# A change to a kernel

A Trainium2 kernel in Tile for eight cores. Each change is traced through the code before it is run; then its result is given, and at the end why.

## The inputs

From the reference program:

~~~python
D_MODEL = 1024
BATCH = 1
SEQ = 1024
DEPTH = 2
GRID_W = 64
CTX_LEN = 256
EPS = 1e-6
ROPE_BASE = 10000.0
CONV_CH = 256
CONV_K = 31
RET_HEADS = 4
RET_DK = 64
RET_DV = 64
RET_CHUNK = 64
MLA_HEADS = 8
MLA_Q_RANK = 256
MLA_KV_RANK = 128
MLA_NOPE = 64
MLA_ROPE = 32
MLA_V = 64
D_MIX = CONV_CH + RET_HEADS * RET_DV + MLA_HEADS * MLA_V
PROJ_SIZES = (2 * CONV_CH, RET_HEADS * RET_DK, RET_HEADS * RET_DK, RET_HEADS * RET_DV, RET_HEADS * RET_DV,
              MLA_Q_RANK, MLA_KV_RANK, MLA_ROPE)
D_IN = 2 * CONV_CH + 2 * RET_HEADS * RET_DK + 2 * RET_HEADS * RET_DV + MLA_Q_RANK + MLA_KV_RANK + MLA_ROPE
D_FF = ((8 * D_MODEL // 3 + 255) // 256) * 256
ATTN_BLOCK = 128
kernel_name = "hybrid_conv_retention_mla_dit_block"
_drawn_inputs = setup_float32
def setup_float32(seed: int = 0) -> dict:
    key = jax.random.key(0)
    ks = iter(jax.random.split(key, 32))
    L = DEPTH
    def nrm(shape, scale):
        return jax.random.normal(next(ks), shape, jnp.float32) * scale
    def gain(n):
        return 1.0 + nrm((L, n), 0.02)
    base = jnp.log1p(-jnp.power(2.0, -5.0 - jnp.arange(RET_HEADS, dtype=jnp.float32)))
    return {
        "x": nrm((BATCH, SEQ, D_MODEL), 1.0),
        "c": nrm((BATCH, D_MODEL), 1.0),
        "ctx": nrm((BATCH, CTX_LEN, D_MODEL), 1.0),
        "c_ctx": nrm((D_MODEL,), 1.0),
        "mod_w": nrm((L, D_MODEL, 6 * D_MODEL), 0.5 * D_MODEL ** -0.5),
        "mod_b": nrm((L, 6 * D_MODEL), 0.02),
        "pre1_g": gain(D_MODEL),
        "post1_g": gain(D_MODEL),
        "pre2_g": gain(D_MODEL),
        "post2_g": gain(D_MODEL),
        "w_in": nrm((L, D_MODEL, D_IN), D_MODEL ** -0.5),
        "conv_w": nrm((L, CONV_K, CONV_CH), CONV_K ** -0.5),
        "conv_b": nrm((L, CONV_CH), 0.02),
        "conv_ln_g": gain(CONV_CH),
        "conv_ln_b": nrm((L, CONV_CH), 0.02),
        "ret_log_decay": base[None, None, :] * jnp.exp(nrm((L, 2, RET_HEADS), 0.1)),
        "ret_gn_g": gain(RET_HEADS * RET_DV),
        "mla_q_norm_g": gain(MLA_Q_RANK),
        "mla_w_uq": nrm((L, MLA_Q_RANK, MLA_HEADS * (MLA_NOPE + MLA_ROPE)), MLA_Q_RANK ** -0.5),
        "mla_kv_norm_g": gain(MLA_KV_RANK),
        "mla_w_ukv": nrm((L, MLA_KV_RANK, MLA_HEADS * (MLA_NOPE + MLA_V)), MLA_KV_RANK ** -0.5),
        "w_out": nrm((L, D_MIX, D_MODEL), D_MIX ** -0.5),
        "ffn_w_in": nrm((L, D_MODEL, 2 * D_FF), D_MODEL ** -0.5),
        "ffn_w_out": nrm((L, D_FF, D_MODEL), D_FF ** -0.5),
    }
def setup_float32(seed=0):
    import zlib
    import numpy as np
    out = dict(_drawn_inputs(seed))
    spreads = {}
    factors = {'pre1_g': 4.381,
     'post1_g': 6.546,
     'pre2_g': 5.027,
     'post2_g': 6.865,
     'conv_b': 5.706,
     'conv_ln_g': 35.566,
     'conv_ln_b': 36.165,
     'ret_gn_g': 8.0,
     'mla_q_norm_g': 8.0,
     'mla_kv_norm_g': 8.0}
    for name, (base, spread) in spreads.items():
        noise = np.random.default_rng([zlib.crc32(name.encode()), seed]).standard_normal(out[name].shape)
        drawn = base * np.exp(spread * noise) if base else spread * noise
        out[name] = __import__('jax').numpy.asarray(drawn.astype(out[name].dtype))
    for name, factor in factors.items():
        out[name] = (out[name] * factor).astype(out[name].dtype)
    return out
def setup_inputs():
    return {k: jnp.asarray(v).astype(jnp.bfloat16) for k, v in setup_float32(0).items()}
~~~

## The kernel

This version passes the check below. Parts that the changes do not touch are left out, as marked.

~~~python
import numpy as np
import concourse.bass as bass
import concourse.tile as tile
from concourse import mybir
F32 = mybir.dt.float32
F16 = mybir.dt.float16
BF = mybir.dt.bfloat16
ALU = mybir.AluOpType
ACT = mybir.ActivationFunctionType
AX = mybir.AxisListType
PSUM = bass.MemoryType.PSUM
RG = [list(range(8))]
EIGHT = ("core_a", "core_b", "hbm")
D = 1024
NT = 160
NL = 128
FF = 2816
EPS = 1e-6
# ... lines 19 to 27 left out
def _tables():
# ... lines 29 to 32 left out
    for r in range(8):
# ... lines 34 to 45 left out
        def rope_tab(width, parts):
            f = width // 4
            inv = 10000.0 ** (-np.arange(f) / f)
# ... lines 49 to 66 left out
    ident = np.eye(128)
# ... lines 68 to 79 left out
def kernel(tc, ins, outs):
    nc = tc.nc
    V, S, G, T, Q = nc.vector, nc.scalar, nc.gpsimd, nc.tensor, nc.sync
    core_np, shared_np = _tables()
    FC = core_np.shape[2]
    core_tab = nc.inline_tensor(core_np, name="core_tab")
    shared_tab = nc.inline_tensor(shared_np, name="shared_tab")
    pid = nc.sync.partition_id()
    import contextlib
    es = contextlib.ExitStack()
# ... lines 90 to 109 stand in the diff
        c2 = cst.tile([128, 2], BF, name="c2")
# ... lines 111 to 118 stand in the diff
        xin = wk.tile([128, 1024], BF, tag="Pt", name="xin")
        Q.dma_start(xin[:], ins["x"][0])
        cin = wk.tile([32, 1024], BF, tag="Pt", name="cin")
        Q.dma_start(cin[:], ins["ctx"][0])
        sh = cst.tile([128, 384], F16, name="sh")
        S.dma_start(sh[:], shared_tab[:, :])
        ident, rot64, rot32 = sh[:, 0:128], sh[:, 128:256], sh[:, 256:384]
# ... lines 126 to 128 left out
        for n, nb in (("pre1_g", 8), ("post1_g", 8), ("pre2_g", 8), ("post2_g", 8), ("conv_b", 2), ("conv_ln_g", 2),
# ... lines 130 to 132 left out
            row += 2 * nb
        pb = cst.tile([96, 128], BF, name="pb")
        S.dma_start(pb[:], ins["mod_b"][:, :].rearrange("l (b p) -> (l b) p", p=128))
        pc = cst.tile([124, 128], BF, name="pc")
        S.dma_start(pc[:], ins["conv_w"][:, :, :].rearrange("l k (b p) -> (l k b) p", p=128))
# ... lines 138 to 145 stand in the diff
        RC, RS = ct[:, 2688:2848], ct[:, 2848:3008]
        MC, MS = ct[:, 3008:3168], ct[:, 3168:3328]
# ... lines 148 to 155 stand in the diff
            t = ps.tile([128, 1024], BF, tag="mm", name="tp")
            T.transpose(t[:, 0:n], src[0:n, :], identb[0:n, 0:n])
            o = cst.tile([128, n], F32, name=name)
            V.tensor_copy(o[:], t[:, 0:n])
# ... lines 160 to 166 left out
        MOD = cst.tile([128, 2, 48, 2], F32, name="MOD")
# ... lines 168 to 172 left out
        def gather(dst, src):
            with tc.collective(replica_groups=RG, shared_outs=[dst], sems=1) as cc:
                inc = cc.remote_dma_broadcast_einops(dst, src, remote_sem=cc.sems[0], repeat="R p f -> S p R f")
                cc.wait_inc(cc.sems[0], inc, acquire=[dst])
        mp0 = cst.tile([128, 32], F32, name="mp0")
        mg0 = cst.tile([128, 8, 32], F32, name="mg0")
        mod_part(0, 0, mp0[:])
        gather(mg0[:], mp0[:])
        xT = one.tile([128, 8, NT], F32, name="xT")
# ... lines 182 to 192 left out
        def par(n, l):
            r0, nb = off[n]
            return PT[:, r0 + l * nb:r0 + (l + 1) * nb]
        V.reduce_sum(MOD[:, 0, 0:16, :], mg0[:].rearrange("p r (b v) -> p b v r", v=2), axis=AX.X)
        V.tensor_tensor(MOD[:, 0, 0:16, :], MOD[:, 0, 0:16, :], MB[:, 0:16].unsqueeze(2).broadcast_to([128, 16, 2]), ALU.add)
        lg = cst.tile([128, 16], F32, name="lg")
        V.tensor_copy(lg[:], lgb[:])
        def scaled(n, l, f, name):
            o = cst.tile([128, off[n][1]], F32, name=name)
            V.tensor_scalar(o[:], par(n, l), f, None, ALU.mult)
# ... lines 203 to 220 stand in the diff
            Q.dma_start(wq, ins["mla_w_uq"][l].rearrange("(k p) n -> p k n", p=128))
            wkv_ = ring.tile([128, 2048], BF, tag="w", name="w")
            wkv = wkv_[:, 0:1024].rearrange("p (h e) -> p h e", h=8)
            Q.dma_start(wkv, ins["mla_w_ukv"][l].rearrange("p (h e) -> p h e", h=8))
            wq2 = wk.tile([128, 2, 768], BF, tag="wuq2", name="wuq2", bufs=1)
            wqv = wq.rearrange("p k (h e) -> p k h e", h=8)
            wk2 = wk.tile([128, 8, 64], BF, tag="wk2", name="wk2", bufs=1)
            G.tensor_copy(wk2[:], wkv[:, :, 0:64])
            for k in range(2):
                G.tensor_copy(wq2[:, k, 0:512].rearrange("p (h e) -> p h e", h=8), wqv[:, k, :, 0:64])
# ... lines 231 to 242 stand in the diff
            gather(mg1[:], mp1[:])
            V.reduce_sum(MOD[:, 0, 16:48, :], mg1[:, :, 0:64].rearrange("p r (b v) -> p b v r", v=2), axis=AX.X)
            V.reduce_sum(MOD[:, 1, :, :], mg1[:, :, 64:160].rearrange("p r (b v) -> p b v r", v=2), axis=AX.X)
            V.tensor_tensor(MOD[:, 0, 16:48, :], MOD[:, 0, 16:48, :], MB[:, 16:48].unsqueeze(2).broadcast_to([128, 32, 2]), ALU.add)
# ... lines 247 to 270 left out
        def build_diag(l):
            dg = one.tile([128, 31, 2, 128], F16, tag="dg", name="dg")
            for k in range(31):
                for b in range(2):
                    i = (l * 31 + k) * 2 + b
# ... lines 276 to 368 stand in the diff
                tr = mmt()
                trv = tr[:, 0:320].rearrange("p (b t) -> p b t", b=2)
                T.matmul(trv[:, :, 0:width], rot64, raw[:, :, 0:width], start=True, stop=True)
                a = wk.tile([128, 2, NT], F16, tag="ra", name="ra", bufs=1)
                V.tensor_tensor(a[:, :, 0:width], raw[:, :, 0:width], RC[:, 0:width].unsqueeze(1).broadcast_to([128, 2, width]), ALU.mult)
# ... lines 374 to 390 stand in the diff
                T.transpose(tt[:, 128 * b:128 * (b + 1)], vraw[:, b, 0:128], ident)
            V.tensor_copy(G2[:, 384:640], tt[:, 0:256])
            t = mmt()
# ... lines 394 to 407 left out
            else:
                G.memset(YP[:, :, 158:220], 0.0)
            G.tensor_copy(ev[:, 0, 0], YP[:, :, 15:30])
            G.tensor_copy(ev[:, 1, 0], YP[:, :, 128:143])
# ... lines 412 to 418 stand in the diff
            for b in range(2):
# ... lines 420 to 430 stand in the diff
                gemm8(tv[:, b, 0:W], win[512], 128 * b, 128, h, W)
            qT = wk.tile([128, 2, NT], F16, tag="qT", name="qT", bufs=1)
            rope64(tv[:, :, 0:W], qT[:, :, 0:W], 1.0, W)
            t = mmt()
# ... lines 435 to 461 left out
            ra = wk.tile([128, 2, NT], F16, tag="ra", name="ra", bufs=1)
            V.tensor_tensor(ra[:, :, 0:W], raw[:, :, 0:W], MC[:, 0:W].unsqueeze(1).broadcast_to([128, 2, W]), ALU.mult)
            rb = wk.tile([128, 2, NT], F16, tag="rb", name="rb", bufs=1)
# ... lines 465 to 475 stand in the diff
                GP1 = {0: coef_g(0, "post1_g", 16, "GP1_0"), 1: coef_g(1, "post1_g", 16, "GP1_1")}
# ... lines 477 to 571 stand in the diff
                V.tensor_copy(kvc[:, b], R2[:, :, 160 * b + 128:160 * b + 160])
                V.tensor_copy(kvc[:, 2 + b], R2[:, :, 320 + 32 * b:352 + 32 * b])
            kvcv = kvc[:].rearrange("p a r t -> p a (r t)")
# ... lines 575 to 580 left out
            acc = acct("ro")
            if not last:
                accc = acct("roc")
            for hd in range(4):
                p0, b = 64 * (hd % 2), hd // 2
# ... lines 586 to 588 left out
                for n in range(2):
                    t = stt_()
                    for i in range(4):
                        kb = 4 * n + i
# ... lines 593 to 607 left out
            ttv = tt[:, 0:320].rearrange("p (b t) -> p b t", b=2)
            for seg, (a, np_, c0) in enumerate(((acc, 128, 0), (None if last else accc, 32, 128))):
                if a is None:
                    continue
                av = a[0:np_, 0:256].rearrange("p (h e) -> p h e", h=4)
# ... lines 613 to 616 left out
                V.tensor_tensor(d[0:np_], av, mu[0:np_].broadcast_to([np_, 4, 64]), ALU.subtract)
                d2 = wk.tile([128, 4, 64], F32, tag="gd2", name="gd2", bufs=1)
                G.tensor_tensor(d2[0:np_], d[0:np_], d[0:np_], ALU.mult)
# ... lines 620 to 627 stand in the diff
                    T.transpose(ttv[:, b, c0:c0 + np_], yr[0:np_, 2 * b:2 * b + 2, :].rearrange("p h e -> p (h e)"), ident[0:np_, 0:np_])
            for b in range(2):
                V.scalar_tensor_tensor(mix[:, 2 + b, 0:W], ttv[:, b, 0:W], gn05[:, b:b + 1], sg[:, b, 0:W], ALU.mult, ALU.mult)
            for side in range(2):
# ... lines 632 to 636 left out
                for seg in range(1 if last else 2):
                    o0 = (0, 158)[seg] if side == 0 else (143, 205)[seg]
# ... lines 639 to 653 left out
            acc = acct()
            for b in range(2):
                T.matmul(acc[:, 0:W], onesm[:], cdh[:, b, 0:W], start=(b == 0), stop=(b == 1))
            acc2 = acct()
            for b in range(2):
# ... lines 659 to 669 stand in the diff
                th = wk.tile([128, NT], F32, tag="th2", name="th2")
                S.activation(th[:, 0:W], zt[:, 0:W], ACT.Tanh, scale=0.5, bias=lnb05[:, b:b + 1])
                V.tensor_scalar(zt[:, 0:W], zt[:, 0:W], 0.5, lnb05[:, b:b + 1], ALU.mult, ALU.add)
                V.scalar_tensor_tensor(mix[:, b, 0:W], th[:, 0:W], 1.0, zt[:, 0:W], ALU.add, ALU.mult)
            yp = wk.tile([128, 8, NT], F32, tag="yp", name="yp", bufs=1)
            acc = acct()
            for i in range(4):
                for m in range(2):
                    t = mmt()
                    gemm8(t[:, 0:W], wout[i], 128 * m, 128, mix, W)
# ... lines 680 to 686 stand in the diff
                for m in range(2):
                    t = mmt()
# ... lines 689 to 697 stand in the diff
            yp = wk.tile([128, 8, NT], F32, tag="yp", name="yp", bufs=1)
            acc = acct()
            for i in range(4):
                ws = [chunk(ins["ffn_w_out"][l, 128 * k0:128 * k1, 256 * i:256 * (i + 1)], k1 - k0, 256) for k0, k1 in ((0, 8), (8, 16), (16, 22))]
                for m in range(2):
                    t = mmt()
                    for k in range(22):
                        T.matmul(t[:, 0:W], ws[k // 8][:, k % 8, 128 * m:128 * m + 128], hid[:, k, 0:W], start=(k == 0), stop=(k == 21))
                    post(t[:, 0:W], 2 * i + m, GP2[l], yp, acc, W)
# ... lines 707 to 713 stand in the diff
        for hf in range(2):
            t = mmt()
            for i in range(4):
                T.transpose(t[:, 128 * i:128 * i + 128], xT[:, 4 * hf + i, 0:128], identf[:])
# ... lines 718 to 721 left out
~~~

## The check

Each version is built for the chip and then run in the instruction-level simulator with its race detector on. The run must end, and the outputs must be finite and agree with the reference within bounds. A version can fail by a data race, a semaphore race, a deadlock, NaN or inf, wrong values, a read of memory that it has not written, or a refusal by the build. The simulator fills memory that was never written with NaN and refuses most reads of bytes that still belong to an earlier tile. Tile gives a tile its slot at its first write; tiles of one tag take their slots in the order in which the code first writes them, while other ready work may be reordered; a deadlock over slots is found when the kernel is built.

## Change 1, to the kernel above

~~~diff
--- before.py
+++ after.py
@@ -90,20 +90,24 @@
     with es:
         P = lambda name, bufs=1, **k: es.enter_context(tc.tile_pool(name=name, bufs=bufs, **k))
         cst = P("cst")
-        ring = P("ring", 13)
+        ring = P("ring", 12)
         wk = P("wk", 2)
         one = P("one")
-        ps = P("ps", 4, space=PSUM)
+        ps = P("ps", 3, space=PSUM)
         pst = P("pst", 2, space=PSUM)
-        pacc = P("pacc", 2, space=PSUM)
+        pacc = P("pacc", 3, space=PSUM)
         def mmt(name="mm"):
             return ps.tile([128, 512], F32, tag="mm", name=name)
         def stt_(name="st"):
             return pst.tile([128, 512], F32, tag="st", name=name)
         def acct(name="acc"):
             return pacc.tile([128, 512], F32, tag="acc", name=name)
-        def chunk(src, nk, n):
+        def hold(w, gate):
+            if gate is not None:
+                G.tensor_copy(w[0:1, 0:1], gate)
+        def chunk(src, nk, n, gate=None):
             w = ring.tile([128, 2048], BF, tag="w", name="w")
+            hold(w, gate)
             wv = w[:, 0:nk * n].rearrange("p (k n) -> p k n", k=nk)
             Q.dma_start(wv, src.rearrange("(k p) n -> p k n", p=128))
             return wv
@@ -111,8 +115,9 @@
         Q.dma_start(c2[:, 0:1], ins["c"][0, :].rearrange("(p o) -> p o", o=1))
         Q.dma_start(c2[:, 1:2], ins["c_ctx"][:].rearrange("(p o) -> p o", o=1))
         mw = {}
-        def load_mod(l, g):
+        def load_mod(l, g, gate=None):
             w = ring.tile([128, 2048], BF, tag="w", name="w")
+            hold(w, gate)
             Q.dma_start(w[:], ins["mod_w"][l, :, 2048 * g:2048 * (g + 1)])
             mw[l, g] = w
         load_mod(0, 0)
@@ -138,8 +143,6 @@
         lgb = cst.tile([128, 16], BF, name="lgb")
         S.dma_start(lgb[:], ins["ret_log_decay"][:, :, :].rearrange("l d h -> (l d h)").rearrange("(o n) -> o n", o=1).broadcast_to([128, 16]))
         ct = cst.tile([128, FC], F16, name="ct")
-        Q.dma_start(ct[:], core_tab[bass.ds(pid, 1), :, :].rearrange("o p f -> (o p) f"))
-        o_ = 0
         dplus, dminus = ct[:, 0:1024], ct[:, 1024:2048]
         cf, cb = ct[:, 2048:2304], ct[:, 2304:2560]
         dcp, dcm = ct[:, 2560:2624], ct[:, 2624:2688]
@@ -148,8 +151,30 @@
         hm = ct[:, 3328:3344]
         identb = cst.tile([128, 128], BF, name="identb")
         V.tensor_copy(identb[:], ident)
-        ones = cst.tile([128, 128], BF, name="ones")
+        ones = cst.tile([128, 128], F16, name="ones")
         V.memset(ones[:], 1.0)
+        inv = {}
+        for n_ in (1024, 128, 256):
+            inv[n_] = cst.tile([128, 1], BF, name=f"inv{n_}")
+            V.memset(inv[n_][:], 1.0 / n_)
+        mhalf = cst.tile([128, 4], F32, name="mhalf")
+        V.memset(mhalf[:], -0.5)
+        PK = cst.tile([128, 1088], F16, name="PK")
+        PV = cst.tile([128, 8, 66], F16, name="PV")
+        KEc = cst.tile([128, 4, 256], F16, name="KEc")
+        KOc = cst.tile([128, 4, 256], F16, name="KOc")
+        VVc = cst.tile([128, 2, 8, 66], F16, name="VVc")
+        QE = cst.tile([128, 4, NT], F16, name="QE")
+        QO = cst.tile([128, 4, NT], F16, name="QO")
+        PKE = PK[:, 0:512].rearrange("p (j t) -> p j t", j=4)
+        PKO = PK[:, 512:1024].rearrange("p (j t) -> p j t", j=4)
+        for ke, ko in ((PKE, PKO), (KEc, KOc)):
+            G.memset(ke[96:128, :, :], 1.0)
+            G.memset(ko[0:32, :, :], 0.0)
+            G.memset(ko[0:1, :, :], 1.0)
+        G.memset(QO[0:32, :, :], 0.0)
+        G.memset(PV[:, :, 64:66], 1.0)
+        G.memset(VVc[:, :, :, 64:66], 1.0)
         onesm = cst.tile([128, 128], F16, name="onesm")
         V.memset(onesm[:], 1.0 / 256)
         def tr_params(src, n, name):
@@ -203,18 +228,24 @@
             return o
         def coef_a(l, gname, blk, name):
             o = cst.tile([128, 8, 2], F32, name=name)
-            V.tensor_scalar(o[:], MOD[:, l, blk:blk + 8, :], 1.0, 32.0, ALU.add, ALU.mult)
+            V.tensor_scalar(o[:], MOD[:, l, blk:blk + 8, :], 1.0, None, ALU.add)
             V.tensor_tensor(o[:], o[:], par(gname, l).unsqueeze(2).broadcast_to([128, 8, 2]), ALU.mult)
             return o
         def coef_g(l, gname, blk, name):
             o = cst.tile([128, 8, 2], F32, name=name)
-            V.tensor_scalar(o[:], MOD[:, l, blk:blk + 8, :], 32.0, None, ALU.mult)
-            V.tensor_tensor(o[:], o[:], par(gname, l).unsqueeze(2).broadcast_to([128, 8, 2]), ALU.mult)
+            V.tensor_tensor(o[:], MOD[:, l, blk:blk + 8, :], par(gname, l).unsqueeze(2).broadcast_to([128, 8, 2]), ALU.mult)
             return o
         A1 = {0: coef_a(0, "pre1_g", 8, "A1_0")}
         win_order = [(1792, 1952), (768, 1024), (1024, 1280), (1536, 1792), (512, 768), (0, 256), (256, 512), (1280, 1536)]
         def load_win(l):
             return {a: chunk(ins["w_in"][l, :, a:b], 8, b - a) for a, b in win_order}
+        def win_first():
+            out = {}
+            for i, (a, b) in enumerate(win_order):
+                out[a] = chunk(ins["w_in"][0, :, a:b], 8, b - a, gate=mg0[0:1, 0, 0:1] if i else None)
+                if i == 2:
+                    Q.dma_start(ct[:, 2688:FC], core_tab[bass.ds(pid, 1), :, 2688:FC].rearrange("o p f -> (o p) f"))
+            return out
         def load_uqkv(l):
             wq_ = ring.tile([128, 2048], BF, tag="w", name="w")
             wq = wq_[:, 0:1536].rearrange("p (k n) -> p k n", k=2)
@@ -231,12 +262,15 @@
                 for i in range(2):
                     G.tensor_copy(wq2[:, k, 512 + 128 * i:640 + 128 * i].rearrange("p (j e) -> p j e", j=4), wqv[:, k, i::2, 64:96])
             return wq2, wk2, wkv
-        win = load_win(0)
+        win = win_first()
         uqkv = load_uqkv(0)
-        for l, g in ((0, 1), (0, 2), (1, 0), (1, 1), (1, 2)):
-            load_mod(l, g)
         mp1 = cst.tile([128, 160], F32, name="mp1")
         mg1 = wk.tile([128, 8, 160], F32, tag="yp", name="mg1", bufs=1)
+        def load_rest(gate):
+            for i, (l, g) in enumerate(((0, 1), (0, 2), (1, 0), (1, 1), (1, 2))):
+                load_mod(l, g, gate)
+                if i == 1:
+                    Q.dma_start(ct[:, 0:2688], core_tab[bass.ds(pid, 1), :, 0:2688].rearrange("o p f -> (o p) f"))
         def mod_rest():
             for i, (l, g) in enumerate(((0, 1), (0, 2), (1, 0), (1, 1), (1, 2))):
                 mod_part(l, g, mp1[:, 32 * i:32 * (i + 1)])
@@ -276,93 +310,126 @@
                     e = G if (2 * k + b) % 2 else V
                     e.tensor_scalar(dg[:, k, b, :], ident, CW[:, i:i + 1], 0.5, ALU.mult, ALU.mult)
             return dg
-        def rstd_from(acc, n, width, name, eps_scale=None):
-            r = wk.tile([128, NT], F32, tag="rstd", name=name)
-            V.tensor_scalar(r[:, 0:width], acc[:, 0:width], float(n * EPS), None, ALU.add)
-            S.activation(r[:, 0:width], r[:, 0:width], ACT.Ln)
-            S.activation(r[:, 0:width], r[:, 0:width], ACT.Exp, scale=-0.5)
-            return r
+        def sums(acc, sq, b, nb, width, n):
+            T.matmul(acc[:, 0:1], sq[:, 0:128], inv[n][:], start=(b == 0), stop=(b == nb - 1 and width == 128))
+            if width > 128:
+                T.matmul(acc[:, 1:2], sq[:, 32:160], inv[n][:], start=False, stop=(b == nb - 1))
+        def rstd(acc, width, name, eps=EPS):
+            ne = 2 if width > 128 else 1
+            v = wk.tile([128, 2], F32, tag="rv", name=name)
+            V.tensor_scalar(v[:, 0:ne], acc[:, 0:ne], eps, None, ALU.add)
+            r = wk.tile([128, 2], F32, tag="rr", name=name)
+            G.tensor_tensor(r[:, 0:ne], v[:, 0:ne], mhalf[:, 0:ne], ALU.pow)
+            dgr = wk.tile([128, NT], F16, tag="dgr", name=name)
+            V.tensor_scalar(dgr[:, 0:128], ident, r[:, 0:1], None, ALU.mult)
+            if width > 128:
+                V.tensor_scalar(dgr[:, 128:160], ident[:, 96:128], r[:, 1:2], None, ALU.mult)
+            bt = stt_()
+            T.matmul(bt[:, 0:width], ones[:], dgr[:, 0:width], start=True, stop=True)
+            return bt
+        SEG = ((0, 128), (128, 160))
         def sumsq_x(width):
             acc = acct()
             for b in range(8):
                 sq = wk.tile([128, NT], BF, tag="sq", name="sq", bufs=3)
                 S.activation(sq[:, 0:width], xT[:, b, 0:width], ACT.Square)
-                T.matmul(acc[:, 0:width], ones[:], sq[:, 0:width], start=(b == 0), stop=(b == 7))
-            return rstd_from(acc, D, width, "rx")
+                sums(acc, sq, b, 8, width, 1024)
+            return rstd(acc, width, "rx")
         def modulated(A, l, shblk, width):
             r = sumsq_x(width)
             h = wk.tile([128, 8, NT], F16, tag="h", name="h", bufs=1)
             for b in range(8):
-                e = V if b % 2 == 0 else G
                 t = wk.tile([128, NT], F16, tag="ht", name="ht", bufs=3)
-                e.tensor_tensor(t[:, 0:width], xT[:, b, 0:width], r[:, 0:width], ALU.mult)
-                for v, (c0, c1) in enumerate(((0, 128), (128, 160))):
+                V.tensor_tensor(t[:, 0:width], xT[:, b, 0:width], r[:, 0:width], ALU.mult)
+                for v, (c0, c1) in enumerate(SEG):
                     if c1 > width:
                         continue
-                    e.tensor_scalar(h[:, b, c0:c1], t[:, c0:c1], A[:, b, v:v + 1], MOD[:, l, shblk + b, v:v + 1], ALU.mult, ALU.add)
+                    if b % 2:
+                        V.tensor_scalar(h[:, b, c0:c1], t[:, c0:c1], A[:, b, v:v + 1], MOD[:, l, shblk + b, v:v + 1], ALU.mult, ALU.add)
+                    else:
+                        S.activation(h[:, b, c0:c1], t[:, c0:c1], ACT.Identity, scale=A[:, b, v:v + 1], bias=MOD[:, l, shblk + b, v:v + 1])
             return h
         def gemm8(out, w, c0, m, h, width):
             for k in range(8):
                 T.matmul(out, w[:, k, c0:c0 + m], h[:, k, 0:width], start=(k == 0), stop=(k == 7))
+        def gemm_k(groups, h, width):
+            for k in range(8):
+                for outs_ in groups:
+                    for i, (out, w, c0) in enumerate(outs_):
+                        T.matmul(out, w[:, k, c0:c0 + 128], h[:, k, 0:width], start=(k == 0 and i == 0), stop=(k == 7 and i == len(outs_) - 1))
         def post(psum_blk, b, GP, yp, acc, width):
             sq = wk.tile([128, NT], BF, tag="sq", name="sq", bufs=3)
             S.activation(sq[:, 0:width], psum_blk, ACT.Square)
-            for v, (c0, c1) in enumerate(((0, 128), (128, 160))):
+            for v, (c0, c1) in enumerate(SEG):
                 if c1 > width:
                     continue
                 V.tensor_scalar(yp[:, b, c0:c1], psum_blk[:, c0:c1], GP[:, b, v:v + 1], None, ALU.mult)
-            T.matmul(acc[:, 0:width], ones[:], sq[:, 0:width], start=(b == 0), stop=(b == 7))
-        def residual(yp, acc, width):
-            r = rstd_from(acc, D, width, "ry")
+            sums(acc, sq, b, 8, width, 1024)
+        def residual(yp, acc, width, eps=EPS):
+            r = rstd(acc, width, "ry", eps)
+            rs = wk.tile([128, NT], F32, tag="rs", name="rs", bufs=1)
+            S.copy(rs[:, 0:width], r[:, 0:width])
             for b in range(8):
-                e = V if b % 2 == 0 else G
-                e.tensor_tensor(yp[:, b, 0:width], yp[:, b, 0:width], r[:, 0:width], ALU.mult)
+                e, rr = (G, rs) if b in (2, 4, 7) else (V, r)
+                e.tensor_tensor(yp[:, b, 0:width], yp[:, b, 0:width], rr[:, 0:width], ALU.mult)
                 e.tensor_tensor(xT[:, b, 0:width], xT[:, b, 0:width], yp[:, b, 0:width], ALU.add)
         for l in range(2):
             last = l == 1
             W = NL if last else NT
-            qg = scaled("mla_q_norm_g", l, 16.0, f"qg{l}")
-            kvg = scaled("mla_kv_norm_g", l, 128.0 ** 0.5, f"kvg{l}")
+            qg = par("mla_q_norm_g", l)
+            kvg = par("mla_kv_norm_g", l)
             gn05 = scaled("ret_gn_g", l, 0.5, f"gn05{l}")
             lnb05 = scaled("conv_ln_b", l, 0.5, f"lnb05{l}")
+            wuq, wk2, wukv = uqkv
             h = modulated(A1[l], l, 0, NT)
-            KE = one.tile([128, 4, 1280], F16, tag="KE", name="KE")
-            KO = one.tile([128, 4, 1280], F16, tag="KO", name="KO")
-            VV = one.tile([128, 10, 8, 66], F16, tag="VV", name="VV")
-            QE = one.tile([128, 4, NT], F16, tag="QE", name="QE")
-            QO = one.tile([128, 4, NT], F16, tag="QO", name="QO")
-            G.memset(KE[96:97, :, :], 1.0)
-            G.memset(KO[0:32, :, :], 0.0)
-            G.memset(KO[0:1, :, :], 1.0)
-            G.memset(VV[:, :, :, 64:66], 1.0)
-            G1 = wk.tile([128, 320], F16, tag="G1", name="G1", bufs=1)
             G2 = wk.tile([128, 760], F16, tag="G2", name="G2", bufs=1)
-            R1 = one.tile([128, 8, 320], F16, tag="R1", name="R1")
+            RK = one.tile([128, 8, 1088], F16, tag="RK", name="RK")
+            RV = one.tile([128, 8, 8, 66], F16, tag="RV", name="RV")
             R2 = one.tile([128, 8, 760], F16, tag="R2", name="R2")
             w = win[1792]
             krw = wk.tile([128, 8, 4, 32], BF, tag="krw", name="krw", bufs=1)
             G.tensor_copy(krw[:], w[:, :, 128:160].unsqueeze(2).broadcast_to([128, 8, 4, 32]))
-            t = mmt()
-            gemm8(t[:, 0:NT], w, 0, 128, h, NT)
+            krwv = krw[:].rearrange("p k j e -> p k (j e)")
+            t, tkk, tvv = mmt(), mmt(), mmt()
+            two = lambda q: q[:, 0:320].rearrange("p (b t) -> p b t", b=2)
+            tv, tkv, tvw = two(t), two(tkk), two(tvv)
+            gemm_k([[(tv[:, 0], w, 0), (tv[:, 1], krwv, 0)],
+                    [(tkv[:, 0], win[768], 0), (tkv[:, 1], win[768], 128)],
+                    [(tvw[:, 0], win[1024], 0), (tvw[:, 1], win[1024], 128)]], h, NT)
             sq = wk.tile([128, NT], BF, tag="sq", name="sq", bufs=3)
-            S.activation(sq[:], t[:, 0:NT], ACT.Square)
+            S.activation(sq[:], tv[:, 0], ACT.Square)
             acc = acct()
-            T.matmul(acc[:, 0:NT], ones[:], sq[:], start=True, stop=True)
-            t2 = mmt()
-            for k in range(8):
-                T.matmul(t2[:, 0:NT], krw[:, k, :, :], h[:, k, :], start=(k == 0), stop=(k == 7))
-            r = rstd_from(acc, 128, NT, "rckv")
-            V.scalar_tensor_tensor(G1[:, 0:160], t[:, 0:NT], kvg[:, 0:1], r[:], ALU.mult, ALU.mult)
+            sums(acc, sq, 0, 1, NT, 128)
+            r = rstd(acc, NT, "rckv")
             krr = wk.tile([128, NT], F16, tag="krr", name="krr", bufs=1)
-            S.copy(krr[:], t2[:, 0:NT])
-            t3 = mmt()
+            S.copy(krr[:], tv[:, 1])
+            t3 = acct()
             T.matmul(t3[:, 0:NT], rot32, krr[:], start=True, stop=True)
-            ta = wk.tile([128, NT], F32, tag="ta", name="ta", bufs=1)
-            V.tensor_tensor(ta[:], t2[:, 0:NT], MC, ALU.mult)
-            tb = wk.tile([128, NT], F32, tag="tb", name="tb", bufs=1)
+            ckf = wk.tile([128, NT], F32, tag="ckf", name="ckf", bufs=1)
+            V.tensor_scalar(ckf[:], tv[:, 0], kvg[:, 0:1], None, ALU.mult)
+            ckn = wk.tile([128, NT], F16, tag="ckn", name="ckn", bufs=1)
+            V.tensor_tensor(ckn[:], ckf[:], r[:, 0:NT], ALU.mult)
+            t4 = acct()
+            for j in range(4):
+                T.matmul(t4[:, 128 * j:128 * j + 128], wk2[:, 2 * j:2 * j + 2, :], ckn[:, 0:128], start=True, stop=True)
+            t5 = acct()
+            T.matmul(t5[:], ckn[:, 0:128], wukv[:, :, 64:128], start=True, stop=True)
+            ta = wk.tile([128, NT], F16, tag="ta", name="ta", bufs=1)
+            V.tensor_tensor(ta[:], krr[:], MC, ALU.mult)
+            tb = wk.tile([128, NT], F16, tag="tb", name="tb", bufs=1)
             V.tensor_tensor(tb[:], t3[:, 0:NT], MS, ALU.mult)
-            V.tensor_tensor(G1[:, 160:320], ta[:], tb[:], ALU.add)
-            gather(R1[:], G1[:])
+            kro = wk.tile([128, NT], F16, tag="kro", name="kro", bufs=1)
+            V.tensor_tensor(kro[:], ta[:], tb[:], ALU.add)
+            V.tensor_copy(PKE[64:96], kro[64:96, 0:128].unsqueeze(1).broadcast_to([32, 4, 128]))
+            V.tensor_copy(PKO[32:64], kro[32:64, 0:128].unsqueeze(1).broadcast_to([32, 4, 128]))
+            G.tensor_copy(PK[:, 1056:1088], kro[:, 128:160])
+            G.tensor_copy(PK[:, 1024:1056], ckn[:, 128:160])
+            t4v = t4[:].rearrange("p (j t) -> p j t", j=4)
+            S.copy(PKE[0:64], t4v[0:64])
+            V.tensor_copy(PKO[64:128], t4v[64:128])
+            gather(RK[:], PK[:])
+            S.copy(PV[:, :, 0:64], t5[:].rearrange("p (h e) -> p h e", h=8))
+            gather(RV[:].rearrange("p r h e -> p r (h e)"), PV[:].rearrange("p h e -> p (h e)"))
             def rope64(src, dst, scale, width):
                 raw = wk.tile([128, 2, NT], F16, tag="raw", name="raw", bufs=1)
                 S.activation(raw[:, :, 0:width], src, ACT.Copy, scale=scale)
@@ -374,17 +441,9 @@
                 b = wk.tile([128, 2, NT], F16, tag="rb", name="rb", bufs=1)
                 V.tensor_tensor(b[:, :, 0:width], trv[:, :, 0:width], RS[:, 0:width].unsqueeze(1).broadcast_to([128, 2, width]), ALU.mult)
                 V.tensor_tensor(dst, a[:, :, 0:width], b[:, :, 0:width], ALU.add)
-            t = mmt()
-            tv = t[:, 0:320].rearrange("p (b t) -> p b t", b=2)
-            for b in range(2):
-                gemm8(tv[:, b, :], win[768], 128 * b, 128, h, NT)
-            rope64(tv, G2[:, 0:320].rearrange("p (b t) -> p b t", b=2), 0.125, NT)
-            t = mmt()
-            tv = t[:, 0:320].rearrange("p (b t) -> p b t", b=2)
-            for b in range(2):
-                gemm8(tv[:, b, :], win[1024], 128 * b, 128, h, NT)
+            rope64(tkv, G2[:, 0:320].rearrange("p (b t) -> p b t", b=2), 0.125, NT)
             vraw = wk.tile([128, 2, NT], F16, tag="vraw", name="vraw", bufs=1)
-            S.copy(vraw[:], tv)
+            S.copy(vraw[:], tvw)
             G.tensor_copy(G2[:, 320:384].rearrange("p (b t) -> p b t", b=2), vraw[:, :, 128:160])
             tt = ps.tile([128, 1024], F16, tag="mm", name="tp")
             for b in range(2):
@@ -412,7 +471,6 @@
             G.tensor_copy(ev[:, 0, 1], YP[:, :, 173:188])
             G.tensor_copy(ev[:, 1, 1], YP[:, :, 190:205])
             gather(R2[:], G2[:])
-            wuq, wk2, wukv = uqkv
             t = mmt()
             tcq = t[:, 0:320].rearrange("p (b t) -> p b t", b=2)
             acc = acct()
@@ -420,11 +478,13 @@
                 gemm8(tcq[:, b, 0:W], win[1536], 128 * b, 128, h, W)
                 sq = wk.tile([128, NT], BF, tag="sq", name="sq", bufs=3)
                 S.activation(sq[:, 0:W], tcq[:, b, 0:W], ACT.Square)
-                T.matmul(acc[:, 0:W], ones[:], sq[:, 0:W], start=(b == 0), stop=(b == 1))
-            r = rstd_from(acc, 256, W, "rcq")
+                sums(acc, sq, b, 2, W, 256)
+            r = rstd(acc, W, "rcq")
             cqn = wk.tile([128, 2, NT], F16, tag="cqn", name="cqn", bufs=1)
             for b in range(2):
-                V.scalar_tensor_tensor(cqn[:, b, 0:W], tcq[:, b, 0:W], qg[:, b:b + 1], r[:, 0:W], ALU.mult, ALU.mult)
+                cqf = wk.tile([128, NT], F32, tag="cqf", name="cqf")
+                V.tensor_scalar(cqf[:, 0:W], tcq[:, b, 0:W], qg[:, b:b + 1], None, ALU.mult)
+                V.tensor_tensor(cqn[:, b, 0:W], cqf[:, 0:W], r[:, 0:W], ALU.mult)
             t = mmt()
             tv = t[:, 0:320].rearrange("p (b t) -> p b t", b=2)
             for b in range(2):
@@ -465,11 +525,11 @@
             V.tensor_tensor(rb[:, :, 0:W], tv[:, :, 0:W], MS[:, 0:W].unsqueeze(1).broadcast_to([128, 2, W]), ALU.mult)
             rq = wk.tile([128, 2, NT], F16, tag="rq", name="rq", bufs=1)
             V.tensor_tensor(rq[:, :, 0:W], ra[:, :, 0:W], rb[:, :, 0:W], ALU.add)
-            G.memset(QO[0:32, :, :], 0.0)
             for j in range(4):
                 G.tensor_copy(QE[64:96, j, 0:W], rq[32 * j:32 * j + 32, 0, 0:W])
                 G.tensor_copy(QO[32:64, j, 0:W], rq[32 * j:32 * j + 32, 1, 0:W])
             if l == 0:
+                load_rest(RK[0:1, 7, 0:1])
                 Mk = build_mask(0)
                 dg = build_diag(0)
                 mod_rest()
@@ -477,95 +537,114 @@
                 A2 = {0: coef_a(0, "pre2_g", 32, "A2_0"), 1: coef_a(1, "pre2_g", 32, "A2_1")}
                 GP2 = {0: coef_g(0, "post2_g", 40, "GP2_0"), 1: coef_g(1, "post2_g", 40, "GP2_1")}
                 A1[1] = coef_a(1, "pre1_g", 8, "A1_1")
-            wout = [chunk(ins["w_out"][l, :, 256 * i:256 * (i + 1)], 8, 256) for i in range(4)]
+            wout = [chunk(ins["w_out"][l, :, 256 * i:256 * (i + 1)], 8, 256, gate=R2[0:1, 7, 0:1]) for i in range(4)]
             ckc = wk.tile([128, 8, 32], F16, tag="ckc", name="ckc", bufs=1)
-            V.tensor_copy(ckc[:], R1[:, :, 128:160])
+            V.tensor_copy(ckc[:], RK[:, :, 1024:1056])
             ckcv = ckc[:].rearrange("p r t -> p (r t)")
-            for j in range(4):
-                wkp = wk2[:, 2 * j:2 * j + 2, :]
-                for n, (c0, c1) in enumerate(((0, 512), (512, 1024), (1024, 1280))):
-                    t = mmt()
-                    rhs = R1[:, 4 * n:4 * n + 4, 0:128] if n < 2 else ckcv
-                    T.matmul(t[:, 0:c1 - c0], wkp, rhs, start=True, stop=True)
-                    S.copy(KE[0:64, j, c0:c1], t[0:64, 0:c1 - c0])
-                    S.copy(KO[64:128, j, c0:c1], t[64:128, 0:c1 - c0])
-                for (KT, p0) in ((KE, 64), (KO, 32)):
-                    e = G if p0 == 64 else V
-                    e.tensor_copy(KT[p0:p0 + 32, j, 0:1024].rearrange("p (r t) -> p r t", r=8), R1[p0:p0 + 32, :, 160:288])
-                    e.tensor_copy(KT[p0:p0 + 32, j, 1024:1280].rearrange("p (r t) -> p r t", r=8), R1[p0:p0 + 32, :, 288:320])
-            wv = wukv[:, :, 64:128]
-            for kb in range(10):
+            V.tensor_copy(KEc[64:96].rearrange("p j (r t) -> p j r t", r=8), RK[64:96, :, 1056:1088].unsqueeze(1).broadcast_to([32, 4, 8, 32]))
+            V.tensor_copy(KOc[32:64].rearrange("p j (r t) -> p j r t", r=8), RK[32:64, :, 1056:1088].unsqueeze(1).broadcast_to([32, 4, 8, 32]))
+            for n in range(2):
                 t = mmt()
-                lhsT = R1[:, kb, 0:128] if kb < 8 else ckcv[:, 128 * (kb - 8):128 * (kb - 8) + 128]
-                T.matmul(t[:], lhsT, wv, start=True, stop=True)
-                V.tensor_copy(VV[:, kb, :, 0:64], t[:].rearrange("p (h e) -> p h e", h=8))
+                for i in range(2):
+                    T.matmul(t[:, 256 * i:256 * i + 256], wk2[:, 4 * n + 2 * i:4 * n + 2 * i + 2, :], ckcv, start=True, stop=True)
+                tq = t[:].rearrange("p (j t) -> p j t", j=2)
+                S.copy(KEc[0:64, 2 * n:2 * n + 2], tq[0:64])
+                S.copy(KOc[64:128, 2 * n:2 * n + 2], tq[64:128])
+            for kb in range(2):
+                t = mmt()
+                T.matmul(t[:], ckcv[:, 128 * kb:128 * kb + 128], wukv[:, :, 64:128], start=True, stop=True)
+                S.copy(VVc[:, kb, :, 0:64], t[:].rearrange("p (h e) -> p h e", h=8))
             mix = wk.tile([128, 8, NT], F16, tag="mix", name="mix", bufs=1)
             att = wk.tile([128, 8, 64], F16, tag="att", name="att", bufs=1)
-            attc = wk.tile([32, 8, 64], F16, tag="attc", name="attc", bufs=1)
+            attc = wk.tile([64, 4, 64], F16, tag="attc", name="attc", bufs=1)
             negm = wk.tile([128, 8], F16, tag="negm", name="negm", bufs=1)
             negc = wk.tile([128, 2], F16, tag="negc", name="negc", bufs=1)
-            for par_, (KT, QT, kr0, row0) in enumerate(((KE, QE, 96, 96), (KO, QO, 128, 0))):
-                mx = wk.tile([128, 4, 3], F32, tag="mx", name="mx")
-                for j in range(4):
-                    for n, (c0, c1) in enumerate(((0, 512), (512, 1024), (1024, 1280))):
+            mx = wk.tile([128, 8, 3], F32, tag="mx", name="mx", bufs=1)
+            accs = [acct("av0"), acct("av1")]
+            accc = None if last else acct("avc")
+            SIDE = ((KEc, QE, 96, 96, 97, 0), (KOc, QO, 128, 0, 128, 512))
+            def score_max(par_, js):
+                Kc, QT, kr0, row0, kr1, o0 = SIDE[par_]
+                for j in js:
+                    i8 = 4 * par_ + j
+                    for n in range(3):
                         t = mmt()
-                        T.matmul(t[:, 0:c1 - c0], QT[0:kr0, j, 0:128], KT[0:kr0, j, c0:c1], start=True, stop=True)
-                        V.reduce_max(mx[:, j, n:n + 1], t[:, 0:c1 - c0], axis=AX.X)
-                nm = negm[:, 4 * par_:4 * par_ + 4]
-                V.tensor_reduce(nm, mx[:], AX.X, ALU.max, negate=True)
-                if not last:
-                    t = mmt()
-                    for j in range(4):
-                        T.matmul(t[32 * j:32 * j + 32, 0:256], QT[0:kr0, j, 128:160], KT[0:kr0, j, 1024:1280], start=True, stop=True, tile_position=(0, 32 * j))
-                    V.tensor_reduce(negc[:, par_:par_ + 1], t[:, 0:256], AX.X, ALU.max, negate=True)
+                        if n < 2:
+                            rhs, nn = RK[0:kr0, 4 * n:4 * n + 4, o0 + 128 * j:o0 + 128 * j + 128], 512
+                        else:
+                            rhs, nn = Kc[0:kr0, j, :], 256
+                        T.matmul(t[:, 0:nn], QT[0:kr0, j, 0:128], rhs, start=True, stop=True)
+                        V.reduce_max(mx[:, i8, n:n + 1], t[:, 0:nn], axis=AX.X)
+                i8 = 4 * par_ + js[0]
+                nm = negm[:, i8:i8 + len(js)]
+                V.tensor_reduce(nm, mx[:, i8:i8 + len(js), :], AX.X, ALU.max, negate=True)
+                t = mmt()
+                for i in range(len(js)):
+                    T.matmul(t[row0:row0 + 1, 128 * i:128 * i + 128], nm[:, i:i + 1], ident, start=True, stop=True, tile_position=(0, row0))
+                S.copy(QT[row0:row0 + 1, js[0]:js[-1] + 1, 0:128], t[row0:row0 + 1, 0:128 * len(js)].rearrange("p (j t) -> p j t", j=len(js)))
+            def score_max_ctx(par_):
+                Kc, QT, kr0, row0, kr1, o0 = SIDE[par_]
                 t = mmt()
                 for j in range(4):
-                    T.matmul(t[row0:row0 + 1, 128 * j:128 * j + 128], nm[:, j:j + 1], ident, start=True, stop=True, tile_position=(0, row0))
-                S.copy(QT[row0:row0 + 1, :, 0:128], t[row0:row0 + 1, 0:512].rearrange("p (j t) -> p j t", j=4))
-                if not last:
-                    t = mmt()
-                    T.matmul(t[row0:row0 + 1, 0:128], negc[:, par_:par_ + 1], ident, start=True, stop=True, tile_position=(0, row0))
-                    S.copy(QT[row0:row0 + 1, :, 128:160], t[row0:row0 + 1, 0:128].rearrange("p (j t) -> p j t", j=4))
-                kr1 = 97 if par_ == 0 else 128
-                acc = acct("av")
-                accv = acc[:, 0:264].rearrange("p (j e) -> p j e", j=4)
-                if not last:
-                    accc = acct("avc")
-                    acccv = accc[0:32, 0:264].rearrange("p (j e) -> p j e", j=4)
-                for j in range(4):
+                    T.matmul(t[32 * j:32 * j + 32, 0:256], QT[0:kr0, j, 128:160], Kc[0:kr0, j, :], start=True, stop=True, tile_position=(0, 32 * j))
+                V.tensor_reduce(negc[:, par_:par_ + 1], t[:, 0:256], AX.X, ALU.max, negate=True)
+                t = mmt()
+                T.matmul(t[row0:row0 + 1, 0:128], negc[:, par_:par_ + 1], ident, start=True, stop=True, tile_position=(0, row0))
+                S.copy(QT[row0:row0 + 1, :, 128:160], t[row0:row0 + 1, 0:128].rearrange("p (j t) -> p j t", j=4))
+            def attend(par_, js):
+                Kc, QT, kr0, row0, kr1, o0 = SIDE[par_]
+                accv = accs[par_][:, 0:264].rearrange("p (j e) -> p j e", j=4)
+                for j in js:
                     hh = 2 * j + par_
                     Pt = wk.tile([128, MW], F16, tag="Pt", name="Pt")
+                    pv = Pt[:, 1024:1344].rearrange("p (b t) -> p b t", b=2)
+                    t = stt_()
+                    tv = t[:, 0:320].rearrange("p (b t) -> p b t", b=2)
+                    for i in range(2):
+                        T.matmul(tv[:, i, 0:W], Kc[0:kr1, j, 128 * i:128 * i + 128], QT[0:kr1, j, 0:W], start=True, stop=True)
+                    S.activation(pv[:, :, 0:W], tv[:, :, 0:W], ACT.Exp)
                     for n in range(2):
                         t = stt_()
                         for i in range(4):
                             kb = 4 * n + i
-                            T.matmul(t[:, 128 * i:128 * i + 128], KT[0:kr1, j, 128 * kb:128 * kb + 128], QT[0:kr1, j, 0:128], start=True, stop=True)
+                            T.matmul(t[:, 128 * i:128 * i + 128], RK[0:kr1, kb, o0 + 128 * j:o0 + 128 * j + 128], QT[0:kr1, j, 0:128], start=True, stop=True)
                         S.activation(Pt[:, 512 * n:512 * n + 512], t[:], ACT.Exp)
-                    t = stt_()
-                    tv = t[:, 0:320].rearrange("p (b t) -> p b t", b=2)
-                    pv = Pt[:, 1024:1344].rearrange("p (b t) -> p b t", b=2)
-                    for i in range(2):
-                        T.matmul(tv[:, i, 0:W], KT[0:kr1, j, 1024 + 128 * i:1152 + 128 * i], QT[0:kr1, j, 0:W], start=True, stop=True)
-                    S.activation(pv[:, :, 0:W], tv[:, :, 0:W], ACT.Exp)
-                    for kb in range(10):
-                        lhsT = Pt[:, 128 * kb:128 * kb + 128] if kb < 8 else pv[:, kb - 8, 0:128]
-                        T.matmul(accv[:, j, 0:65], lhsT, VV[:, kb, hh, 0:65], start=(kb == 0), stop=(kb == 9))
+                    for kb in (8, 9):
+                        T.matmul(accv[:, j, 0:65], pv[:, kb - 8, 0:128], VVc[:, kb - 8, hh, 0:65], start=(kb == 8 and j == 0), stop=False)
                     if not last:
+                        av = accc[32 * par_:32 * par_ + 32, 0:264].rearrange("p (j e) -> p j e", j=4)
                         for kb in (8, 9):
-                            T.matmul(acccv[:, j, 0:65], pv[:, kb - 8, 128:160], VV[:, kb, hh, 0:65], start=(kb == 8), stop=(kb == 9))
+                            T.matmul(av[:, j, 0:65], pv[:, kb - 8, 128:160], VVc[:, kb - 8, hh, 0:65], start=(kb == 8 and j == 0), stop=(kb == 9 and j == 3), tile_position=(0, 32 * par_))
+                    for kb in range(8):
+                        T.matmul(accv[:, j, 0:65], Pt[:, 128 * kb:128 * kb + 128], RV[:, kb, hh, 0:65], start=False, stop=(kb == 7 and j == 3))
+            def finish(a, np0, np_, dst, par_):
+                accv = a[np0:np0 + np_, 0:264].rearrange("p (j e) -> p j e", j=4)
                 rc = wk.tile([128, 4, 1], F32, tag="rc", name="rc")
-                V.reciprocal(rc[:], accv[:, :, 64:65])
-                V.tensor_tensor(att[:, par_::2, :], accv[:, :, 0:64], rc[:].broadcast_to([128, 4, 64]), ALU.mult)
-                if not last:
-                    rcc = wk.tile([32, 4, 1], F32, tag="rcc", name="rcc")
-                    V.reciprocal(rcc[:], acccv[:, :, 64:65])
-                    V.tensor_tensor(attc[:, par_::2, :], acccv[:, :, 0:64], rcc[:].broadcast_to([32, 4, 64]), ALU.mult)
+                V.reciprocal(rc[np0:np0 + np_], accv[:, :, 64:65])
+                V.tensor_tensor(dst, accv[:, :, 0:64], rc[np0:np0 + np_].broadcast_to([np_, 4, 64]), ALU.mult)
+            steps = [(0, (0, 1)), (0, (2, 3)), (1, (0, 1)), (1, (2, 3))]
+            if not last:
+                score_max_ctx(0)
+            score_max(*steps[0])
+            for i, st in enumerate(steps):
+                if i + 1 < 4:
+                    if i == 1 and not last:
+                        score_max_ctx(1)
+                    score_max(*steps[i + 1])
+                attend(*st)
+                if i == 1:
+                    finish(accs[0], 0, 128, att[:, 0::2, :], 0)
+            finish(accs[1], 0, 128, att[:, 1::2, :], 1)
+            if not last:
+                for p_ in range(2):
+                    finish(accc, 32 * p_, 32, attc[32 * p_:32 * p_ + 32, :, :], p_)
             tt = ps.tile([128, 1024], F16, tag="mm", name="tp")
             ttv = tt[:, 0:640].rearrange("p (b t) -> p b t", b=4)
             for b in range(4):
                 T.transpose(ttv[:, b, 0:128], att[:, 2 * b:2 * b + 2, :].rearrange("p h e -> p (h e)"), ident)
                 if not last:
-                    T.transpose(ttv[:, b, 128:160], attc[:, 2 * b:2 * b + 2, :].rearrange("p h e -> p (h e)"), ident[0:32, 0:32])
+                    for p_ in range(2):
+                        T.transpose(ttv[64 * p_:64 * p_ + 64, b, 128:160], attc[32 * p_:32 * p_ + 32, b, :], ident[32 * p_:32 * p_ + 32, 32 * p_:32 * p_ + 32], tile_position=(32 * p_, 64 * p_))
             V.tensor_copy(mix[:, 4:8, 0:W], ttv[:, :, 0:W])
             kvc = wk.tile([128, 4, 8, 32], F16, tag="kvc", name="kvc", bufs=1)
             for b in range(2):
@@ -620,8 +699,9 @@
                 vr = wk.tile([128, 4, 1], F32, tag="vr", name="vr")
                 V.reduce_sum(vr[0:np_], d2[0:np_], axis=AX.X)
                 V.tensor_scalar(vr[0:np_], vr[0:np_], 1.0 / 64, EPS, ALU.mult, ALU.add)
-                S.activation(vr[0:np_], vr[0:np_], ACT.Ln)
-                S.activation(vr[0:np_], vr[0:np_], ACT.Exp, scale=-0.5)
+                vq = wk.tile([128, 4, 1], F32, tag="vq", name="vq")
+                G.tensor_tensor(vq[0:np_], vr[0:np_], mhalf[0:np_, :].unsqueeze(2), ALU.pow)
+                vr = vq
                 yr = wk.tile([128, 4, 64], F16, tag="yr", name="yr", bufs=1)
                 V.tensor_tensor(yr[0:np_], d[0:np_], vr[0:np_].broadcast_to([np_, 4, 64]), ALU.mult)
                 for b in range(2):
@@ -659,11 +739,8 @@
                 V.tensor_tensor(cd[:, b, 0:W], cd[:, b, 0:W], acc[:, 0:W], ALU.subtract)
                 sq = wk.tile([128, NT], BF, tag="sq", name="sq", bufs=3)
                 S.activation(sq[:, 0:W], cd[:, b, 0:W], ACT.Square)
-                T.matmul(acc2[:, 0:W], ones[:], sq[:, 0:W], start=(b == 0), stop=(b == 1))
-            r = wk.tile([128, NT], F32, tag="rstd", name="rln")
-            V.tensor_scalar(r[:, 0:W], acc2[:, 0:W], 1.0 / 256, EPS, ALU.mult, ALU.add)
-            S.activation(r[:, 0:W], r[:, 0:W], ACT.Ln)
-            S.activation(r[:, 0:W], r[:, 0:W], ACT.Exp, scale=-0.5)
+                sums(acc2, sq, b, 2, W, 256)
+            r = rstd(acc2, W, "rln")
             for b in range(2):
                 zt = wk.tile([128, NT], F32, tag="zt", name="zt")
                 V.scalar_tensor_tensor(zt[:, 0:W], cd[:, b, 0:W], par("conv_ln_g", l)[:, b:b + 1], r[:, 0:W], ALU.mult, ALU.mult)
@@ -680,7 +757,7 @@
                     post(t[:, 0:W], 2 * i + m, GP1[l], yp, acc, W)
             residual(yp, acc, W)
             h = modulated(A2[l], l, 24, W)
-            hid = one.tile([128, 22, NT], F16, tag="KE", name="hid")
+            hid = one.tile([128, 22, NT], F16, tag="RK", name="hid")
             for c in range(11):
                 wu = chunk(ins["ffn_w_in"][l, :, 256 * c:256 * (c + 1)], 8, 256)
                 wg = chunk(ins["ffn_w_in"][l, :, FF + 256 * c:FF + 256 * (c + 1)], 8, 256)
@@ -689,9 +766,11 @@
                     tv = t[:, 0:320].rearrange("p (b t) -> p b t", b=2)
                     gemm8(tv[:, 1, 0:W], wg, 128 * m, 128, h, W)
                     gemm8(tv[:, 0, 0:W], wu, 128 * m, 128, h, W)
-                    s_ = wk.tile([128, NT], F16, tag="silu", name="silu", bufs=3)
-                    S.activation(s_[:, 0:W], tv[:, 1, 0:W], ACT.Silu)
-                    V.tensor_tensor(hid[:, 2 * c + m, 0:W], tv[:, 0, 0:W], s_[:, 0:W], ALU.mult)
+                    s_ = wk.tile([128, NT], F32, tag="silu", name="silu", bufs=3)
+                    S.activation(s_[:, 0:W], tv[:, 1, 0:W], ACT.Tanh, scale=0.5)
+                    s2 = wk.tile([128, NT], F32, tag="silu2", name="silu2", bufs=3)
+                    V.scalar_tensor_tensor(s2[:, 0:W], s_[:, 0:W], 1.0, tv[:, 1, 0:W], ALU.add, ALU.mult)
+                    V.tensor_tensor(hid[:, 2 * c + m, 0:W], tv[:, 0, 0:W], s2[:, 0:W], ALU.mult)
             if not last:
                 Mk = build_mask(1)
                 dg = build_diag(1)
@@ -707,7 +786,7 @@
             if not last:
                 win = load_win(1)
                 uqkv = load_uqkv(1)
-            residual(yp, acc, W)
+            residual(yp, acc, W, 4 * EPS)
         fo = wk.tile([128, 1024], BF, tag="Pt", name="fo")
         identf = cst.tile([128, 128], F32, name="identf")
         V.tensor_copy(identf[:], ident)
~~~

### Trace

**Step 1. The hunks in order.**
- Pools: `ring` 13 to 12; `ps` 4 to 3; `pacc` 2 to 3; `hold` adds a one-element GpSimd write before a weight DMA.
- `load_mod` takes a gate.
- The `ct` load is removed from the prologue.
- `ones` becomes F16; `inv`, `mhalf`, PK, PV, KEc, KOc, VVc, QE and QO are added in `cst`; memsets are made once.
- The coefficients lose 32; `win_first` and `load_rest` load `ct` in two parts.
- `rstd_from` becomes `sums` and `rstd` (columns, pow, diagonal, broadcast matmul in tag "st").
- The layer head: keys and values are built locally, and RK and RV are gathered.
- Retention k and v take `tkv` and `tvw`; the `cq` norm is rewritten.
- `G.memset(QO[0:32, :, :], 0.0)` is removed before the rope copies; `load_rest` is added.
- Attention is rewritten around `score_max`, `score_max_ctx`, `attend` and `finish`.
- The group norm takes pow on GpSimd and the conv norm uses the new rstd; `hid` moves to tag "RK"; Silu becomes Tanh; the FFN residual's eps becomes 4·EPS.

**Step 2. PSUM.** 3 + 2 + 3 = 8 one-bank slots, which is all of them. At the layer head `t, tkk, tvv` fill "mm". The next "mm" tile is `tr` in `rope64`. It needs a slot back, such as that of `t`, whose last readers are `krr` and `ckf`, both earlier. Tag "acc" sees acc, t3, t4, t5; t5 needs a slot back, such as that of acc, whose last reader is the first line of `rstd`. In attention av0, av1 and avc hold all three, and nothing there asks for a fourth. No cycle.

**Step 3. The ring.** Writes run: mod(0,0), eight win chunks, two uqkv: 11 of 12. `load_rest` writes five more; (0,1) takes slot 12 and (0,2) needs a release. mod(0,0) is used by `mod_part(0, 0, ...)` and the win chunks by gemms, all coded earlier. Only the `wukv` tile stays live, until the context values. Four wout then fit. At the end of layer 0, three `ws` and ten loads make 13, and the thirteenth waits for `ws` tiles whose matmuls come earlier. `hold` writes `w[0:1, 0:1]`, which the DMA overwrites; both write that element, so they are ordered. No deadlock over slots.

**Step 4. Does `ct` arrive before its readers?** RC to `hm` are columns 2688 onward, loaded at i == 2 of `win_first`, before any rope. Columns 0:2688 arrive in `load_rest` before `build_mask(0)`. Whether an omitted line reads them sooner cannot be seen.

**Step 5. `sums` and `rstd`.** Width 160, nb = 8. At b = 0 column 0 has start=True and clears the bank's bits; column 1 has start=False, finds its bit clear and overwrites, as the Trainium skill's PSUM page describes. At b = 4 and 7 both add. Column 1 uses `sq[:, 32:160]`, so partitions 96 to 127 hold tokens 128 to 159, and `ident[:, 96:128]` picks just those rows. The all-ones matmul puts r(token) in each column. The means replace sums, and 32, 16 and sqrt(128) leave the gains: consistent. GpSimd reads `v` and `mhalf` in SBUF only. Whether its tensor_tensor takes pow the Trainium skill does not say.

**Step 6. The FFN scale.** (tanh(g/2)+1)·g = 2·silu(g). y doubles, its mean square quadruples, and eps is 4·EPS. The ratio is unchanged.

**Step 7. Keys.** PKE rows 0:64 come from `t4v`, 64:96 from `kro`, and row 96 is one. PKO rows 0:32 are zero except row 0, which is one; 32:64 come from `kro` and 64:128 from `t4v`. The later writes leave rows 96 and 0 alone, so setting these once is sound for both layers. PV columns 64:66 and VVc likewise stay at one.

**Step 8. Is QO equally constant?** Its rows 0:32 are zeroed by `G.memset(QO[0:32, :, :], 0.0)` in the prologue, once. `score_max` ends with `S.copy(QT[row0:row0 + 1, js[0]:js[-1] + 1, 0:128], ...)`, and `SIDE[1]` gives QT = QO, row0 = 0. So row 0 is not constant. In layer 0 the score matmul reads `QT[0:kr0, j, 0:128]` with kr0 = 128, row 0 being 0. The max m0 is right and row 0 becomes −m0. For QE, kr0 = 96 leaves row 96 out of the max, so that side is safe.

**Step 9. Layer 1, side 1.** The old code made a new QO each layer and cleared rows 0:32 before the rope copies; both are gone. The visible layer writes touch `QO[32:64]` and row 0 only after the max. The omitted lines 435 to 461 precede the removed memset; a clear of QO there is not shown. The matmul therefore contracts row 0 = −m0 against key row 0 = 1, giving s − m0. `negm` becomes m0 − max(s) and overwrites row 0. `attend` forms s − max(s) + m0, so the exponent at the largest key is m0 instead of 0. Steps (1,(0,1)) and (1,(2,3)) both do this, for all four odd heads.

**Step 10. How large is m0?** A common factor exp(m0) would cancel if finite. `Pt` is F16, which overflows above about e^11. Gains of 8 multiply both norms: q and k elements have spread near 8. A 64-long dot product has spread near 512, and the rope part adds to it. Divided by sqrt(96), which the omitted q code presumably applies, that is above 50. The maximum over 1280 keys is well above 100, past e^88, the fp32 limit. Exp gives inf, the column-64 sum is inf, its reciprocal 0, and inf·0 in `finish` is NaN.

**Step 11. Context max.** `score_max_ctx(1)` runs only in layer 0, where row 0 is still zero in columns 128:160. It is unharmed.

**Step 12. The rest of attention.** accv: start only at kb 8, j 0; later columns find clear bits. `accc` halves sit in partitions 0:32 and 32:64, separate quadrants, each with its own start. The attc transposes use positions (32p, 64p) matching `attc[32 * p_:...]` and `ttv[64 * p_:...]`. Block b holds heads 2b and 2b+1: right.

**Step 13. RK and `hid`.** `hid` needs 3520 elements in a slot of 8704. The layer 1 gather names its destination in `shared_outs` and `acquire`, and the tag orders it after `hid`.

**Step 14. Space.** Removed: KE, KO, VV, R1, one ring slot and small tiles, about 42 KiB. Added: RK, RV, PK, PV, KEc, KOc, VVc and work tiles, about 41 KiB. Little movement.

**Step 15. Weighing.** The build should accept this and layer 0 should run correctly. The certain fault is the stale −m0 in QO row 0 when layer 1 takes its odd-head maxima; it holds on every schedule, as the data flow itself is wrong. With scores this size the exponential overflows before normalization. The forecast is inf, then NaN, in layer 1's attention. The residual doubt is the builder's view of pow and the unseen lines.

Verdict before the run: it produces NaN or inf (chance of passing: 4 in 100).

### Result

The version produced NaN or inf.

~~~text
concourse.bass_interp.WorkerFailure: Worker process crashed during simulation: 1 (exit code 1), 2 (exit code 1), 3 (exit code 1), 4 (exit code 1), 5 (exit code 1), 6 (exit code 1), 7 (exit code 1), 8 (exit code 1)
Worker 1 raised bass_rust.NonfiniteError: dt.float32@st_3471_set:[[512, 128], [160, 2], [1, 128]]_acted has 3512 nonfinite elements, 10.7177734375%
(The other workers' errors are in this exception's `raised`, and on stderr.)
~~~

## Trying a fix

Step 9 found this fault. The two runs of 128 columns, 160 apart, in `st_3471` are `tv[:, :, 0:W]` with W = 128, layer 1's context exponential; its 3512 nonfinite elements fit the stale row 0. Row 0 of `QO` must be zero before each layer's maxima.

~~~diff
--- before.py
+++ after.py
@@ -526,4 +526,5 @@
             rq = wk.tile([128, 2, NT], F16, tag="rq", name="rq", bufs=1)
             V.tensor_tensor(rq[:, :, 0:W], ra[:, :, 0:W], rb[:, :, 0:W], ALU.add)
+            G.memset(QO[0:32, :, :], 0.0)
             for j in range(4):
                 G.tensor_copy(QE[64:96, j, 0:W], rq[32 * j:32 * j + 32, 0, 0:W])
~~~

The memset waits for layer 0's reads of `QO` and comes before layer 1's maxima, so the odd-head scores carry no old maximum and every exponent stays near or below zero. `QE` needs nothing, because its maximum stops at row 95. No tile or slot is added. Layer 1's remaining attention and FFN, and the final comparison, have not run yet and could hold a fault of values that the overflow hid. Chance of passing: 86 in 100.

The patched version passed the check.

The pass confirms that the stale row was the fault and that the overflow hid no second one; the patched version was not run on a chip. The patch cures the fault. It gives up the once-only clear of `QO`, and layer 1's clear has to wait for layer 0's reads of the tile. Row 0 alone would do, since the printed writes leave rows 1 to 31 at zero; the clear could also stand at the layer head.

## Why change 1 failed

The rule comes from the code: row 0 of `QO` must be zero while side 1 takes its maxima, because `kr0` is 128 and the key row there is one. In the kernel before the change, `G.memset(QO[0:32, :, :], 0.0)` ran in each layer. On a chip the same stale row and overflow would arise: the code's arithmetic does harm, and it is not only the checker that objects (not run).

The trace in hindsight. The forecast was right, and for the real cause: step 9, prepared by step 8, decided it, and step 10 gave the overflow. Recounted, the 11 of 12 ring slots and the 3520 against 8704 elements for `hid` hold.

Step 10 guessed the sqrt(96) scale, and steps 4 and 9 met left-out lines. The patched version, one memset apart, settles that `ALU.pow` on GpSimd builds, that the left-out lines do not read the `ct` columns too early, and, together with the failure, that they do not clear row 0 of `QO` before layer 1's maxima. The message reports the Exp result itself; the later NaN in `finish` was not reached.

To carry over. When a per-layer tile and its clear are hoisted to run once, check every row that the layer later overwrites and that the next layer reads before rewriting, here the row of QO that holds the negated maximum.
